# A change to a kernel

A Trainium2 kernel in Tile. Each change is traced through the code before it is run; then its result is given, and at the end why.

## The inputs

From the reference program:

~~~python
D_MODEL = 1024
BATCH = 1
SEQ = 256
DEPTH = 1
MEM_LEN = 256
EPS = 1e-6
M_HEADS = 4
M_DV = D_MODEL // 8
M_DQK = M_DV // 2
M_CONV = 4
M_CHUNK = 64
A_HEADS = 8
A_KV_HEADS = 2
A_DH = 64
WINDOW = 128
A_BLOCK = 128
X_HEADS = 4
X_DH = D_MODEL // X_HEADS
P_HEADS = 8
P_NKEYS = 128
P_EXPERTS = P_NKEYS * P_NKEYS
P_KEY_DIM = 128
P_TOPK = 16
P_TOKEN_BLOCK = 128
IN_SIZES = (M_HEADS * M_DQK, M_HEADS * M_DQK, M_HEADS * M_DV, M_HEADS * M_DV, M_HEADS, M_HEADS,
            A_HEADS * A_DH, A_KV_HEADS * A_DH, A_KV_HEADS * A_DH)
P_IN = sum(IN_SIZES)
MIX_WIDTH = M_HEADS * M_DV + A_HEADS * A_DH
PLE_DIM = 256
GLA_HEADS = 4
GLA_DK = D_MODEL // 8
GLA_DV = D_MODEL // 4
GLA_GATE_RANK = 16
GLA_GATE_TAU = 16.0
GLA_CHUNK = 64
MOBA_HEADS = 8
MOBA_DH = D_MODEL // 8
MOBA_BLOCK = 256
MOBA_TOPK = 3
MOBA_QCHUNK = 32
D_FF = 4 * D_MODEL
N_IN = sum(IN_SPLITS)
_drawn_inputs = setup_inputs
def setup_inputs(seed=0):
    out = dict(first_inputs(seed))
    for name, value in second_inputs(seed + 1).items():
        if name != "x":
            out[name + "_2"] = value
    return out
def setup_inputs(seed=0):
    import zlib
    import numpy as np
    out = dict(_drawn_inputs(seed))
    spreads = {}
    factors = {'g_mix': 3.775,
     'conv_b': 5.956,
     'b_igate': 200.0,
     'g_mhead': 7.543,
     'sinks': 6.415,
     'g_cross': 8.0,
     'g_mem': 8.0,
     'g_ffn': 8.0,
     'w_pq': 3.794,
     'sub_keys1': 3.843,
     'sub_keys2': 3.874,
     'expert_down': 4.24,
     'expert_up': 3.765,
     'g_final': 2.697,
     'norm_mix_2': 3.126,
     'gla_gate_b_2': 7.831,
     'gla_out_norm_2': 7.355,
     'moba_q_norm_2': 8.0,
     'moba_k_norm_2': 8.0,
     'norm_ple_2': 200.0,
     'norm_mlp_2': 8.0,
     'p_2': 6.369,
     'w_ple_gate_2': 8.0,
     'w_ple_2': 6.352}
    for name, (base, spread) in spreads.items():
        noise = np.random.default_rng([zlib.crc32(name.encode()), seed]).standard_normal(out[name].shape)
        drawn = base * np.exp(spread * noise) if base else spread * noise
        out[name] = __import__('jax').numpy.asarray(drawn.astype(out[name].dtype))
    for name, factor in factors.items():
        out[name] = (out[name] * factor).astype(out[name].dtype)
    return out
~~~

## The kernel

This version passes the check below. Parts that the changes do not touch are left out, as marked.

~~~python
from contextlib import ExitStack
import numpy as np
import concourse.bass as bass
import concourse.tile as tile
from concourse import mybir
from concourse._compat import with_exitstack
import concourse._compat as _compat
def _quiet(msg, *args, **kwargs):
    pass
_compat.warn_once_per_call_stack = _quiet
_compat.log.warn_once_per_call_stack = _quiet
FT = mybir.dt.float32
FR = mybir.dt.float32r
I32 = mybir.dt.int32
F16 = mybir.dt.float16
U32 = mybir.dt.uint32
AF = mybir.ActivationFunctionType
OP = mybir.AluOpType
AX = mybir.AxisListType
PSUM = bass.MemoryType.PSUM
EPS = 1e-6
NEG = -1.0e30
COLS = {}
_n = 0
for _name, _w in (("g_mix", 8), ("g_mem", 8), ("g_cross", 8), ("g_ffn", 8), ("g_final", 8), ("norm_mix", 8),
                  ("norm_mlp", 8), ("norm_ple", 8), ("conv_w", 16), ("conv_b", 4), ("gate_b", 4)):
    COLS[_name] = (_n, _n + _w)
    _n += _w
NCOL = _n
ROWS = {}
_n = 0
for _name, _w in (("b_if", 8), ("sinks", 8), ("g_mhead", 512), ("out_norm", 1024), ("k_norm", 128), ("q_norm", 128)):
    ROWS[_name] = (_n, _n + _w)
    _n += _w
NROW = _n
CHUNKS = {}
_n = 0
for _name, _w in (("avg", 3), ("aq", 4), ("mk", 2), ("mq", 2), ("mv", 4), ("mo", 4), ("xk", 8), ("xv", 8),
                  ("wo", 8), ("xq", 8), ("xo", 8), ("pq", 16), ("lr", 1), ("gk", 4), ("gq", 4), ("gv", 8), ("bk", 8),
                  ("bq", 8), ("bv", 8), ("gr", 8), ("ga", 8), ("gb", 8), ("wa", 8), ("wb", 8), ("wo2", 8), ("up", 32),
                  ("dn", 32), ("ple", 2), ("pg", 8)):
    CHUNKS[_name] = (_n, _n + _w)
    _n += _w
NCHUNK = _n
FIRST = ("mv", "aq:3-4", "avg", "aq:0-3", "mk", "mq", "mo", "xk")
SECOND = ("bk", "bq", "lr", "gv:4-8", "gk:0-3", "bv:4-8", "gk:3-4", "gq", "gv:0-4", "bv:0-4", "gr", "ga", "gb")
ORDER = FIRST + ("wo", "xv:0-4", "xq", "xv:4-8", "xo", "pq", "DOWN", "UP") + SECOND + (
    "wb", "wa", "wo2", "up", "dn", "ple", "pg")
GATE = 32768.0
PAUSES = {("norm0", 1): 1, ("mlstm", 12): 1, ("window", 0): 1, ("window", 3): 2, ("norms", 0): 1, ("norms", 2): 1,
          ("along", 1): 2, ("stream", 0): 1, ("stream", 1): -3, ("stream", 2): -2, ("stream", 4): 1, ("stream", 5): 1,
          ("keys", 0): 1, ("keys", 1): 1, ("keys", 2): 3, ("keys", 3): 1, ("keys", 4): 2, ("queries", 1): 3,
          ("gla", 8): 1, ("gla_out", 2): 1}
PLAN = {"mv0": ("AV",), "aq0": ("AG",), "aq1": ("AV",), "mk0": ("AG",), "wo3": ("AV", "AG"), "wo6": ("AG",),
        "down52": ("AV",), "upw0": ("AV", "AG"), "upw122": ("AG",), "bk1": ("AV",),
        "bq3": ("AG", "AG", "AV"), "bq5": ("AG",), "gk0": ("AV", "AV", "AG"), "gk2": ("AV",), "bv1": ("VG", "AG"),
        "wb0": ("AV", "AG"), "wa0": ("AG",), "wa7": ("AG", "AG", "AV"), "wo23": ("AV", "AV", "AG"), "wo26": ("AG",),
        "up0": ("AV",), "up3": ("AG",), "up5": ("AV", "AV", "AG"), "dn21": ("AV", "AG")}
def chunks(s):
    name, _, part = s.partition(":")
    a, b = CHUNKS[name]
    return [(name, i) for i in (range(*map(int, part.split("-"))) if part else range(b - a))]
class Stream:
    def __init__(self, nc, raw, split, order, depth, ahead):
        self.nc, self.raw, self.split = nc, raw, split
        self.order, self.depth, self.ahead = order, depth, ahead
        self.loaded = self.cut = self.taken = 0
        self.raws, self.parts = {}, {}
        self.plan, self.pattern = {}, ()
    @staticmethod
    def halves(c):
        return (slice(0, 512), slice(512, 1024)) if c == 0 else (slice(0, 1024),)
    def load(self, upto):
        while self.loaded < min(upto, len(self.order)):
            t = self.raw.tile([128, 1024], FT, tag="raw", name="raw")
            for o in self.halves(self.loaded):
                self.nc.sync.dma_start(t[:, o], self.order[self.loaded][1][:, o])
            self.raws[self.loaded] = t
            self.loaded += 1
    def cut_upto(self, upto):
        while self.cut < min(upto, len(self.order)):
            self.load(self.cut + self.depth)
            c = self.cut
            raw = self.raws.pop(c)
            hi = self.split.tile([128, 1024], FR, tag="hi", name="hi")
            lo = self.split.tile([128, 1024], FR, tag="lo", name="lo")
            self.pattern = self.plan.get(self.order[c][0], self.pattern)
            first, second = self.pattern[c % len(self.pattern)]
            for o in self.halves(c):
                if first == "V":
                    self.nc.vector.tensor_copy(hi[:, o], raw[:, o])
                else:
                    self.nc.scalar.copy(hi[:, o], raw[:, o])
                (self.nc.vector if second == "V" else self.nc.gpsimd).tensor_tensor(lo[:, o], raw[:, o], hi[:, o],
                                                                                   op=OP.subtract)
            self.parts[c] = (hi, lo)
            self.cut += 1
    def take(self, name, kept=0):
        assert self.order[self.taken][0] == name, (self.order[self.taken][0], name)
        self.cut_upto(self.taken + self.ahead - kept)
        c = self.taken
        self.taken += 1
        return self.parts.pop(c)
class Chains:
    def __init__(self):
        self.out, self.live = set(), {}
        self.gate, self.held = None, []
    def start(self, name, gen, key=None):
        self.live[name] = [gen, 0, -1, key or name]
    def _step(self, name):
        ch = self.live[name]
        try:
            ch[1] = next(ch[0])
            ch[2] += 1
            if isinstance(ch[1], str):
                ch[1] = (ch[1],)
            if not isinstance(ch[1], tuple):
                ch[1] = max(1, ch[1] + PAUSES.get((ch[3], ch[2]), 0))
        except StopIteration:
            del self.live[name]
            self.out.add(name)
    def evac(self, name, fns):
        self.held.append((name, fns))
        self.flush()
        self.tick()
    def flush(self):
        while self.held and self.gate not in self.live:
            name, fns = self.held.pop(0)
            for fn in fns:
                fn()
            self.out.add(name)
    def tick(self):
        for name in list(self.live):
            ch = self.live[name]
            if isinstance(ch[1], tuple):
                if not self.out.issuperset(ch[1]):
                    continue
                ch[1] = PAUSES.get((ch[3], ch[2]), 0) + 1
            if ch[1] > 1:
                ch[1] -= 1
                continue
            self._step(name)
        self.flush()
    def finish(self, name):
        while name in self.live:
            w = self.live[name][1]
            assert not isinstance(w, tuple) or self.out.issuperset(w), (name, w)
            self._step(name)
        self.flush()
@with_exitstack
def block_kernel(ctx, tc, xT, memT, pT, wst, dwn, upw, keysT, gate_w2, cols, rows, out):
    nc = tc.nc
    V, A, G, T = nc.vector, nc.scalar, nc.gpsimd, nc.tensor
    ctx.enter_context(tc.manual_schedule())
    const = ctx.enter_context(tc.tile_pool(name="const", bufs=1))
    rawp = ctx.enter_context(tc.tile_pool(name="rawp", bufs=4))
    splitp = ctx.enter_context(tc.tile_pool(name="splitp", bufs=3))
    resid = ctx.enter_context(tc.tile_pool(name="resid", bufs=1))
# ... lines 159 to 171 left out
    ones = const.tile([128, 128], FT)
    V.memset(ones, 1.0)
    hT = resid.tile([128, 8, 256], FT)
    XH = resid.tile([128, 8, 256], FR)
    XL = resid.tile([128, 8, 256], FR)
    colt = const.tile([128, NCOL], FT)
    nc.scalar.dma_start(colt, cols)
    xv_ = xT.rearrange("(k p) t -> p k t", p=128)
    for i in range(4):
        nc.sync.dma_start(hT[:, 2 * i:2 * i + 2], xv_[:, 2 * i:2 * i + 2])
        ws.load(i + 1)
    jp = const.tile([128, 128], FT)
    G.iota(jp, pattern=[[1, 128]], base=0, channel_multiplier=-1, allow_small_or_imprecise_dtypes=True)
    iota = const.tile([128, 128], FT)
    G.iota(iota, pattern=[[1, 128]], base=0, channel_multiplier=0, allow_small_or_imprecise_dtypes=True)
    iota2 = const.tile([128, 128, 2], F16)
    V.tensor_copy(iota2, iota[:, :, None].to_broadcast([128, 128, 2]))
    ident = const.tile([128, 128], FT)
    V.tensor_scalar(ident, jp, 0.0, None, op0=OP.is_equal)
    gfm = const.tile([128, 8], FT)
    warmed = const.tile([128, 8], FT)
    rn = const.tile([128, 4], FT)
    nwm = const.tile([128, 16], FT)
    nwi = const.tile([128, 16], I32)
    nww = const.tile([128, 16], FT)
    nwh = const.tile([128, 16], FT)
    acc = resid.tile([128, 256], FT)
    Rb = resid.tile([128, 256], FT)
    def col(name, i=0):
        a, _ = COLS[name]
        return colt[:, a + i:a + i + 1]
    def bank(pool, tag, **kw):
        return pool.tile([128, 512], FT, tag=tag, name=tag, bufs={"mm": 5, "at": 3}[tag], **kw)
    def rsqrt(y, a, scale):
        m = nwm[:, 0:a.shape[1]]
        V.tensor_scalar(m, a, scale, EPS, op0=OP.mult, op1=OP.add)
        newton(y, m)
    def newton(y, m):
        n = m.shape[1]
        i, w, h = nwi[:, 0:n], nww[:, 0:n], nwh[:, 0:n]
        V.tensor_scalar(i, m.bitcast(I32), 1, None, op0=OP.logical_shift_right)
        V.tensor_scalar(h, m, -0.5, None, op0=OP.mult)
        V.tensor_scalar(y.bitcast(I32), i, -1.0, float(0x5F3759DF), op0=OP.mult, op1=OP.add)
        cs = [slice(k, k + 1) for k in range(n)] if n <= 2 else [slice(0, n)]
        for _ in range(3):
            if n > 2:
                V.tensor_tensor(w, y, y, op=OP.mult)
            for c in cs:
                if n > 2:
                    V.tensor_tensor(w, w, h, op=OP.mult)
                else:
                    V.scalar_tensor_tensor(w[:, c], y[:, c], h[:, c], y[:, c], op0=OP.mult, op1=OP.mult)
            for c in cs:
                V.scalar_tensor_tensor(y[:, c], w[:, c], 1.5, y[:, c], op0=OP.add, op1=OP.mult)
    def parts(n, src, g, hi, lo):
        A.activation(hi[:, n], src[:, n], AF.Copy, scale=g)
        V.scalar_tensor_tensor(lo[:, n], src[:, n], g, hi[:, n], op0=OP.mult, op1=OP.subtract)
    def prep(n, src, g, hi, lo, sq):
        parts(n, src, g, hi, lo)
        if n == 0:
            A.activation(acc, src[:, n], AF.Square)
        else:
            q = sq.tile([128, 256], FT, tag="sq", name="sq", bufs=2)
            A.activation(q, src[:, n], AF.Square)
            V.tensor_tensor(acc, acc, q, op=OP.add)
    def spread(pool, tag, nat, dst, tmp):
        ps = bank(pool, tag)[:, 0:256]
        for tb in range(2):
            T.matmul(ps[:, tb * 128:tb * 128 + 128], lhsT=ones, rhs=tmp[:, tb], start=True, stop=True)
        A.copy(dst, ps)
    def norm_chain(pool, tag, work, nat, dst, total=None, gap=1):
        yield 0
        total = acc if total is None else total
        ps = bank(pool, tag)
        for tb in range(2):
            T.matmul(ps[:, tb:tb + 1], lhsT=total[:, tb * 128:tb * 128 + 128], rhs=ones[:, 0:1], start=True, stop=True)
        rsqrt(nat, ps[:, 0:2], 1.0 / 1024)
        dg = work.tile([128, 2, 128], FT, tag="dg", name="dg")
        for tb in range(2):
            V.tensor_scalar(dg[:, tb], ident, nat[:, tb:tb + 1], None, op0=OP.mult)
        yield gap
        spread(pool, tag, nat, dst, dg)
    def mm3(ps, wh, wl, xh, xl, start, stop):
        T.matmul(ps, lhsT=wh, rhs=xh, start=start, stop=False)
        T.matmul(ps, lhsT=wh, rhs=xl, start=False, stop=False)
        T.matmul(ps, lhsT=wl, rhs=xh, start=False, stop=stop)
    def unit_T(pool, name, xs, evac, ks=range(8), needs=()):
        for c in needs:
            ch.finish(c)
        wh, wl = ws.take(name)
        ps = bank(pool, "mm")[:, :256]
        for i, kd in enumerate(ks):
            mm3(ps, wh[:, kd * 128:kd * 128 + 128], wl[:, kd * 128:kd * 128 + 128], xs[0][:, kd], xs[1][:, kd],
                i == 0, i == 7)
        ch.evac(name, [lambda: evac(ps)])
    def pair_T(pool, units, xs, at=6):
        took = [(ws.take(name, k), bank(pool, "mm")[:, :256]) for k, (name, _) in enumerate(units)]
        for ks in (range(at), range(at, 8)):
            for (wh, wl), ps in took:
                for kd in ks:
                    mm3(ps, wh[:, kd * 128:kd * 128 + 128], wl[:, kd * 128:kd * 128 + 128], xs[0][:, kd], xs[1][:, kd],
                        kd == 0, kd == 7)
        for (name, evac), (_, ps) in zip(units, took):
            ch.evac(name, [lambda evac=evac, ps=ps: evac(ps)])
    def unit_N(pool, names, xs, evac, n=512, needs=()):
        for c in needs:
            ch.finish(c)
        pss = [bank(pool, "mm")[:, :n] for _ in range(2)]
        per = 1024 // n
        for c, name in enumerate(names):
            wh, wl = ws.take(name)
            for kd in range(c * per, min(c * per + per, 8)):
                k = kd - c * per
                for tb in range(2):
                    xh, xl = (x[:, kd, tb * 128:tb * 128 + 128] for x in xs)
                    h, l = (w[:, k * n:k * n + n] for w in (wh, wl))
                    T.matmul(pss[tb], lhsT=xh, rhs=h, start=kd == 0, stop=False)
                    T.matmul(pss[tb], lhsT=xh, rhs=l, start=False, stop=False)
                    T.matmul(pss[tb], lhsT=xl, rhs=h, start=False, stop=kd == 7)
            if c < len(names) - 1:
                ch.tick()
        ch.evac(names[-1], [lambda tb=tb: evac(tb, pss[tb]) for tb in range(2)])
    def cut(hi, lo, src):
        A.copy(hi, src)
        V.tensor_tensor(lo, src, hi, op=OP.subtract)
    def times(dst):
        return lambda ps: V.tensor_tensor(dst, ps, Rb, op=OP.mult)
    def add_and_prep(n, gname, work):
        def evac(ps):
            V.tensor_tensor(hT[:, n], ps, hT[:, n], op=OP.add)
            prep(n, hT, col(gname, n), XH, XL, work)
        return evac
    xs = (XH, XL)
    with ExitStack() as es:
        wk = es.enter_context(tc.tile_pool(name="wk", bufs=1))
        psA = es.enter_context(tc.tile_pool(name="psA", bufs=4, space=PSUM))
        rowt = wk.tile([128, 528], FT)
        warm = bank(psA, "at")
        for i in range(14):
            T.matmul(warm[:, 0:128], lhsT=ones, rhs=ones, start=True, stop=True)
        A.activation(warmed, ones[:, 0:8], AF.Copy, scale=ones[:, 0:1])
        G.tensor_tensor(gfm, colt[:, COLS["g_final"][0]:COLS["g_final"][1]],
                        colt[:, COLS["norm_mix"][0]:COLS["norm_mix"][1]], op=OP.mult)
        tri = wk.tile([128, 128], FT)
        G.tensor_scalar(tri, jp, 0.0, None, op0=OP.is_ge)
        maskA = wk.tile([128, 384], FT)
        G.tensor_scalar(maskA[:, 0:128], jp, 0.0, NEG, op0=OP.is_gt, op1=OP.mult)
        G.tensor_scalar(maskA[:, 128:256], jp, 0.0, NEG, op0=OP.is_le, op1=OP.mult)
        G.tensor_copy(maskA[:, 256:384], maskA[:, 0:128])
        sel = wk.tile([4, 4, 128], FT)
        G.tensor_copy(sel, ident[0:4, 0:4, None].to_broadcast([4, 4, 128]))
        memt = wk.tile([128, 8, 256], FT, tag="t8", name="memt")
        for i in range(4):
            for n in (2 * i, 2 * i + 1):
                A.activation(XH[:, n], hT[:, n], AF.Copy, scale=col("g_mix", n))
            if i < 3:
                ws.cut_upto(i + 1)
            for n in (2 * i, 2 * i + 1):
                V.scalar_tensor_tensor(XL[:, n], hT[:, n], col("g_mix", n), XH[:, n], op0=OP.mult, op1=OP.subtract)
        rx = rn[:, 0:2]
        def first_norm():
            yield 1
            nc.scalar.dma_start(rowt, bass.AP(tensor=rows.tensor, offset=rows.offset, ap=[[0, 128], [1, 528]]))
            for i in range(4):
                k2 = slice(2 * i, 2 * i + 2)
                A.activation(memt[:, k2], hT[:, k2], AF.Square)
                if i > 0:
                    G.tensor_tensor(memt[:, 0:2], memt[:, 0:2], memt[:, k2], op=OP.add)
            G.tensor_tensor(acc, memt[:, 0], memt[:, 1], op=OP.add)
            yield 2
            yield from norm_chain(psA, "at", wk, rx, Rb)
        ch.start("norm", first_norm(), "norm0")
        memh = wk.tile([128, 8, 256], FR)
        meml = wk.tile([128, 8, 256], FR)
        accm = wk.tile([128, 256], FT)
        Rm = wk.tile([128, 256], FT)
        rm = wk.tile([128, 2], FT)
        def mem_chain():
            yield "mv3"
            nc.sync.dma_start(memt, memT.rearrange("(k p) t -> p k t", p=128))
            yield "avg2"
            for i in range(5):
                if i < 4:
                    for n in (2 * i, 2 * i + 1):
                        parts(n, memt, col("g_mem", n), memh, meml)
                if i > 0:
                    k2 = slice(2 * i - 2, 2 * i)
                    A.activation(memt[:, k2], memt[:, k2], AF.Square)
                    if i > 1:
                        G.tensor_tensor(memt[:, 0:2], memt[:, 0:2], memt[:, k2], op=OP.add)
                yield 1
            G.tensor_tensor(accm, memt[:, 0], memt[:, 1], op=OP.add)
            yield 1
            yield from norm_chain(psA, "at", wk, rm, Rm, total=accm, gap=2)
        ch.start("mem", mem_chain())
        av = wk.tile([128, 2, 128], FT)
        gz = wk.tile([128, 2, 8], FT)
        em = wk.tile([128, 2, 4], FT)
        rs = wk.tile([128, 2, 4], FT)
        m16 = wk.tile([128, 4096], FT, tag="m16", name="m16")
        E, W = (m16[:, o:o + 1536].rearrange("p (h s) -> p h s", h=4) for o in (0, 1536))
        n16 = wk.tile([128, 4116], FT, tag="n16", name="n16")
        cin = n16[:, 0:1036].rearrange("p (b t) -> p b t", b=4)
        num = n16[:, 1036:2068].rearrange("p (a h d) -> p a h d", a=2, h=4)
        gs, hm = (n16[:, o:o + 1024].rearrange("p (a d) -> p a d", a=2) for o in (2068, 3092))
        V.memset(cin[:, :, 0:3], 0.0)
        cv = m16[:, 3072:4096].rearrange("p (b t) -> p b t", b=4)
        v1 = wk.tile([128, 2, 4, 130], FT)
        G.memset(v1[:, :, :, 128:130], 1.0)
        mixh = wk.tile([128, 8, 256], FR, tag="mixh", name="mixh")
        mixl = wk.tile([128, 8, 256], FR, tag="mixl", name="mixl")
        def mlstm():
            yield "avg2"
            zf = gz[:, :, 4:8]
            lf = wk.tile([128, 2, 4], FT)
            tg = wk.tile([128, 2, 4], FT)
            bs = wk.tile([128, 2, 4], FT)
            V.scalar_tensor_tensor(tg, zf, -1.0, zf, op0=OP.mult, op1=OP.min)
            A.activation(tg, tg, AF.Exp)
            A.activation(tg, tg, AF.Ln, bias=1.0)
            V.scalar_tensor_tensor(lf, zf, 0.0, tg, op0=OP.min, op1=OP.subtract)
            yield 2
            bps = bank(psA, "at")
            T.matmul(bps[:, 0:4], lhsT=tri, rhs=lf[:, 0], start=True, stop=True)
            T.matmul(bps[:, 4:8], lhsT=ones, rhs=lf[:, 0], start=True, stop=False)
            T.matmul(bps[:, 4:8], lhsT=tri, rhs=lf[:, 1], start=False, stop=True)
            V.tensor_copy(bs, bps[:, 0:8].rearrange("p (a b) -> p a b", a=2))
            V.tensor_tensor(rs, gz[:, :, 0:4], bs, op=OP.subtract)
            yield 1
            rps = bank(psA, "at")
            for tb in range(2):
                T.transpose(rps[0:4, tb * 128:tb * 128 + 128], rs[:, tb], ident)
            rT = wk.tile([4, 256], FT)
            V.tensor_copy(rT, rps[0:4, 0:256])
            mT = wk.tile([4, 256], FT)
            V.tensor_tensor_scan(mT, rT, rT, 0.0, op0=OP.max, op1=OP.max)
            yield 1
            mps = bank(psA, "at")
            for tb in range(2):
                T.transpose(mps[:, tb * 4:tb * 4 + 4], mT[:, tb * 128:tb * 128 + 128], ident[0:4, 0:4])
            V.tensor_tensor(em, mps[:, 0:8].rearrange("p (a b) -> p a b", a=2), bs, op=OP.add)
            A.activation(em, em, AF.Exp, scale=-1.0)
            for hp in range(2):
                mb = bank(psA, "at")
                for i in range(2):
                    h = 2 * hp + i
                    T.matmul(mb[:, i * 256:i * 256 + 256], lhsT=sel[:, h], rhs=mT, start=True, stop=True)
                for i in range(2):
                    h = 2 * hp + i
                    V.tensor_scalar(E[:, h, 0:256], mb[:, i * 256:i * 256 + 256], rs[:, 0, h:h + 1], 0.0,
                                    op0=OP.subtract, op1=OP.max)
                    V.tensor_scalar(E[:, h, 256:384], mb[:, i * 256 + 128:i * 256 + 256], rs[:, 1, h:h + 1], 0.0,
                                    op0=OP.subtract, op1=OP.max)
                yield 1
            A.activation(E, E, AF.Exp, scale=-1.0)
            for c0 in (0, 256):
                G.affine_select(E[:, :, c0:c0 + 128], E[:, :, c0:c0 + 128], pattern=[[0, 4], [1, 128]],
                                compare_op=OP.is_ge, fill=0.0, base=0, channel_multiplier=-1)
            yield "mk0", "mk1", "mq0", "mq1"
# ... lines 431 to 445 left out
            den = wk.tile([128, 8], FT)
            ssq = wk.tile([128, 8], FT)
            rh = wk.tile([128, 8], FT)
            for tb in range(2):
                for hp in range(2):
# ... lines 451 to 461 left out
                    for i in range(2):
                        h = 2 * hp + i
                        scr = wk.tile([128, 128], FT, tag="scr", name="scr")
# ... lines 465 to 493 left out
        akT = wk.tile([128, 256], FT)
        akn = wk.tile([128, 2, 128], FT)
        aqT = wk.tile([128, 4, 256], FT)
        spans = ((0, 128), (128, 384))
        def window():
            sA = wk.tile([128, 8, 384], FT, tag="t12", name="sA")
            mxA = wk.tile([128, 8, 2], FT)
            esk = wk.tile([128, 8, 2], FT)
            smA = wk.tile([128, 8, 2], FT)
# ... lines 503 to 541 left out
            for b in range(6):
# ... lines 543 to 548 left out
                if 0 < b < 5:
# ... lines 550 to 555 left out
                    o = outs[b - 1] = wk.tile([128, 2, 128], FT, tag="oW", name="oW")
# ... lines 557 to 559 left out
                if b < 4:
                    for h in (b, b + 4):
# ... lines 562 to 564 left out
                        pas[h] = wk.tile([128, 384], FT, tag="pA", name="pA", bufs=2)
                        A.copy(pas[h], tp)
        def ev_avg(tb, ps):
            A.activation(av[:, tb], ps[:, 0:128], AF.Copy, scale=rx[:, tb:tb + 1])
            A.activation(akn[:, tb], ps[:, 136:264], AF.Copy, scale=rx[:, tb:tb + 1])
            V.scalar_tensor_tensor(gz[:, tb], ps[:, 128:136], rx[:, tb:tb + 1], rowt[:, 0:8], op0=OP.mult, op1=OP.add)
        def ev_conv(ps, b):
            V.tensor_tensor(cin[:, b, 3:259], ps, Rb, op=OP.mult)
            c0 = COLS["conv_w"][0] + 4 * b
            V.tensor_scalar(cv[:, b], cin[:, b, 0:256], colt[:, c0:c0 + 1], col("conv_b", b), op0=OP.mult, op1=OP.add)
            for j in range(1, 4):
                V.scalar_tensor_tensor(cv[:, b], cin[:, b, j:j + 256], colt[:, c0 + j:c0 + j + 1], cv[:, b],
                                       op0=OP.mult, op1=OP.add)
        def ev_mo(tb, ps):
            A.activation(gs[:, tb], ps, AF.Sigmoid, scale=rx[:, tb:tb + 1])
            G.tensor_tensor(gs[:, tb], gs[:, tb], rowt[:, 16:528], op=OP.mult)
        ch.start("window", window())
        ch.start("mlstm", mlstm())
        kxh = wk.tile([128, 8, 256], FR)
        kxl = wk.tile([128, 8, 256], FR, tag="t8", name="kxl")
        def split_times(hi, lo, by, eng):
            def evac(ps):
                q = wk.tile([128, 256], FT, tag="sq", name="sq", bufs=2)
                V.tensor_tensor(q, ps, by, op=OP.mult)
                A.copy(hi, q)
                eng.tensor_tensor(lo, q, hi, op=OP.subtract)
            return evac
        vx = wk.tile([128, 2, 2, 1024], FR)
        def unit_first(name, i):
            key = f"{name}{i}"
            if name == "mv":
                unit_N(psA, [f"mv{k}" for k in range(4)], xs,
                       lambda tb, ps: A.activation(v1[:, tb, :, 0:128], ps.rearrange("p (h d) -> p h d", h=4), AF.Copy,
                                                   scale=rx[:, tb:tb + 1]))
            elif name == "mo":
                unit_N(psA, [f"mo{k}" for k in range(4)], xs, ev_mo)
# ... lines 601 to 606 left out
            else:
                unit_T(psA, key, (memh, meml), split_times(kxh[:, i], kxl[:, i], Rm, G), needs=("mem",))
        for s in FIRST:
            for name, i in chunks(s):
                if i == 0 or name not in ("mv", "mo", "avg"):
                    unit_first(name, i)
        for n in range(8):
            unit_T(psA, f"wo{n}", (mixh, mixl), add_and_prep(n, "g_cross", wk), ks=(4, 5, 6, 7, 0, 1, 2, 3),
                   needs=("window", "mlstm"))
        qx = wk.tile([128, 2, 8, 256], FR, tag="n16", name="qx")
        oh = wk.tile([128, 8, 256], FR, tag="mixh", name="oh")
        ol = wk.tile([128, 8, 256], FR, tag="mixl", name="ol")
        P = wk.tile([128, 4, 2, 256], FT, tag="t12", name="P")
        PT = wk.tile([128, 2, 4, 2, 256], FR, tag="m16", name="PT")
        def cross():
            mx = wk.tile([128, 4, 2], FT)
            sm = wk.tile([128, 4, 2], FT)
# ... lines 624 to 650 left out
            for h in range(4):
# ... lines 652 to 658 left out
                cut(oh[:, 2 * h:2 * h + 2], ol[:, 2 * h:2 * h + 2], ps.rearrange("p (a t) -> p a t", a=2))
        ch.start("norm", norm_chain(psA, "at", wk, rn[:, 2:4], Rb), "norm1")
        ch.start("cross", cross())
        def unit_xv(g):
            def ev(tb, ps):
                hi, lo = (vx[:, k, tb, g * 512:g * 512 + 512] for k in range(2))
                A.activation(hi, ps, AF.Copy, scale=rm[:, tb:tb + 1])
                V.scalar_tensor_tensor(lo, ps, rm[:, tb:tb + 1], hi, op0=OP.mult, op1=OP.subtract)
            unit_N(psA, [f"xv{g * 4 + i}" for i in range(4)], (memh, meml), ev)
        unit_xv(0)
        for n in range(8):
            unit_T(psA, f"xq{n}", xs, split_times(qx[:, 0, n], qx[:, 1, n], Rb, V))
        unit_xv(1)
        for n in range(8):
            unit_T(psA, f"xo{n}", (oh, ol), add_and_prep(n, "g_ffn", wk), needs=("cross",))
    with ExitStack() as es:
        big = es.enter_context(tc.tile_pool(name="big", bufs=1))
        eD = es.enter_context(ExitStack())
        psD = eD.enter_context(tc.tile_pool(name="psD", bufs=4, space=PSUM))
        cb = big.tile([128, 128, 256], FT)
        eT = big.tile([128, 2, 256], F16)
        gT = big.tile([128, 2, 256], F16)
# ... lines 681 to 683 left out
        def carve(shape, dt=FT):
            nonlocal base
            n = int(np.prod(shape[1:]))
            ap = flat[:, base:base + n]
            base += n
            if dt is not FT:
                ap = ap.bitcast(dt)
            if len(shape) == 3:
                ap = ap.rearrange("p (a b) -> p a b", a=shape[1])
            elif len(shape) == 4:
                ap = ap.rearrange("p (a b c) -> p a b c", a=shape[1], b=shape[2])
            return ap
# ... lines 696 to 713 left out
        class _Dg:
            @staticmethod
            def tile(*a, **k):
                return dgt
        ch.start("norm", norm_chain(psD, "at", _Dg, rn[:, 0:2], Rb), "norm2")
        pair_T(psD, [(f"pq{n}", times(qh[:, n])) for n in range(2)], xs)
        for n in range(2, 16):
            unit_T(psD, f"pq{n}", xs, times(qh[:, n]))
        def scores(tb, q4):
            ps = bank(psD, "at")
            for i in range(4):
                hh = q4 * 4 + i
                T.matmul(ps[:, i * 128:i * 128 + 128], lhsT=qh[:, hh, tb * 128:tb * 128 + 128], rhs=kt[:, hh % 2],
                         start=True, stop=True)
            return ps
        held = {}
        for n in range(10):
            if n < 8:
                V.scalar_tensor_tensor(xn[:, n], hT[:, n], col("g_ffn", n), Rb, op0=OP.mult, op1=OP.mult)
                A.copy(XH[:, n], xn[:, n])
                held[n] = scores(n // 4, n % 4)
# ... lines 735 to 739 left out
        def top16(vals, idx, src, scratch):
            V.max(vals[:, 0:8], src)
            V.max_index(idx[:, 0:8], vals[:, 0:8], src)
            V.match_replace(scratch, vals[:, 0:8], src, -3.0e38)
            V.max(vals[:, 8:16], scratch)
            V.max_index(idx[:, 8:16], vals[:, 8:16], scratch)
# ... lines 746 to 788 left out
        def hots(t, o, part):
            def of(x):
                return x[:, t:t + 8].rearrange("p (a s) -> p a s", s=2)[:, :, None, :].to_broadcast(pairs)
            keys = iota2[:, None].to_broadcast(pairs)
            if part == 0:
                V.tensor_tensor(o[:, 0], of(eT[:, 0]), keys, op=OP.is_equal)
                V.tensor_tensor(o[:, 1], of(eT[:, 1]), keys, op=OP.is_equal)
            else:
                V.tensor_tensor(o[:, 2], o[:, 1], of(gT[:, 1]), op=OP.mult)
                V.tensor_tensor(o[:, 1], o[:, 1], of(gT[:, 0]), op=OP.mult)
        def gating():
            yield "routing"
            ready = {}
            def make(t, part):
                if part == 0:
                    ready[t] = big.tile([128, 3, 4, 128, 2], F16, tag="hots", name="hots", bufs=2)
                hots(t, ready[t], part)
# ... lines 806 to 827 left out
        def ev_down(ps, j):
            t = front["t"]
            if t < 256:
                A.activation(cb[:, j, t:256], ps[:, t:256], AF.Gelu)
            if t > 0:
                A.activation(ps[:, 0:t], ps[:, 0:t], AF.Gelu)
                V.tensor_tensor(cb[:, j, 0:t], ps[:, 0:t], cb[:, j, 0:t], op=OP.mult)
            front["j"] = j + 1
# ... lines 836 to 841 left out
        def coef(j):
            hi, lo = (big.tile([128, 256], FR, tag="ring", name="ring", bufs=8) for _ in range(2))
            A.activation(hi, cb[:, j], AF.Copy, scale=1.0 / GATE)
            V.scalar_tensor_tensor(lo, cb[:, j], 1.0 / GATE, hi, op0=OP.mult, op1=OP.subtract)
            coefs[j] = hi, lo
        eD.close()
        psB = ctx.enter_context(tc.tile_pool(name="psB", bufs=4, space=PSUM))
# ... lines 849 to 851 left out
        def up(j, w, n):
            o = sums[n // 2][:, (n % 2) * 256:(n % 2) * 256 + 256]
            wh, wl = (x[:, n * 128:n * 128 + 128] for x in w)
            ch, cl = coefs[j]
            T.matmul(o, lhsT=wh, rhs=ch, start=j == 0 and n % 2 == 0, stop=False)
            T.matmul(o, lhsT=wh, rhs=cl, start=False, stop=False)
            T.matmul(o, lhsT=wl, rhs=ch, start=False, stop=j == 127 and n % 2 == 1)
# ... lines 859 to 864 left out
        sq1, sq2 = (flat[:, o:o + 2048].rearrange("p (k t) -> p k t", k=8) for o in (0, 2048))
        def total(i):
            V.tensor_tensor(sq1[:, 0:2], sq1[:, 0:2], sq1[:, 2 * i:2 * i + 2], op=OP.add)
            G.tensor_tensor(sq2[:, 0:2], sq2[:, 0:2], sq2[:, 2 * i:2 * i + 2], op=OP.add)
        def square(i):
            k2 = slice(2 * i, 2 * i + 2)
            A.activation(sq1[:, k2], hT[:, k2], AF.Square)
# ... lines 872 to 890 left out
    with ExitStack() as es:
        wk = es.enter_context(tc.tile_pool(name="wk2", bufs=1))
        psA = psB
        R1 = wk.tile([128, 256], FT)
        rowt = wk.tile([128, 1280], FT)
        w2 = wk.tile([16, 512], FT)
        rr = wk.tile([128, 2], FT)
        m1 = wk.tile([128, 2], FT)
        dg = wk.tile([128, 2, 128], FT, tag="dg", name="dg")
        def norms():
            yield 2
            for n in range(8):
                A.activation(sq2[:, n], hT[:, n], AF.Square, scale=col("g_final", n))
            for i in range(1, 4):
                total(i)
            V.tensor_tensor(sq1[:, 0], sq1[:, 0], sq1[:, 1], op=OP.add)
            G.tensor_tensor(sq2[:, 0], sq2[:, 0], sq2[:, 1], op=OP.add)
# ... lines 908 to 920 left out
            yield 1
        def along():
            yield "norms"
            yield 1
            spread(psA, "at", rr, Rb, dg)
        def stream():
            yield "along"
            yield 2
            r1 = rn[:, 0:2]
# ... lines 930 to 935 left out
            for n in range(8):
                V.scalar_tensor_tensor(hT[:, n], hT[:, n], col("g_final", n), R1, op0=OP.mult, op1=OP.mult)
                if n % 2:
                    yield 1
        ch.gate = "norms"
        ch.start("norms", norms())
        ch.start("along", along())
        ch.start("stream", stream())
        rst = wk.tile([128, 16, 64], FT, tag="t12", name="rst")
        amask = wk.tile([128, 2, 128], U32)
        tq = wk.tile([128, 128], FT)
        kg = wk.tile([128, 128], FT)
        lrT = wk.tile([16, 256], FT)
        gl = wk.tile([128, 4, 4, 256], FT, tag="t16a", name="gl")
        z, B, ex, gkT = gl[:, 0], gl[:, 1], gl[:, 2], gl[:, 3]
        gm = wk.tile([128, 4, 4, 256], FT, tag="t16b", name="gm")
# ... lines 952 to 957 left out
        qn = wk.tile([128, 2, 1024], FT, tag="t8a", name="qn")
        q2 = wk.tile([128, 4, 128], FT)
        og = wk.tile([128, 2, 2, 1024], FT, tag="t16d", name="og")
        on, gr = og[:, 0], og[:, 1]
        rA = wk.tile([128, 8], FT)
        ssq = wk.tile([128, 8], FT)
        kn = wk.tile([128, 2, 1024], FT, tag="t8b", name="kn")
        qk = wk.tile([128, 2, 8, 256], FT, tag="t16c", name="qk")
        qT, kT = qk[:, 0], qk[:, 1]
        ssk = wk.tile([128, 16], FT)
        rk = wk.tile([128, 16], FT)
        rq = wk.tile([128, 16], FT)
        state = {}
        def gla():
# ... lines 972 to 992 left out
            dec = wk.tile([128, 4, 4], FT)
# ... lines 994 to 1015 left out
            S = wk.tile([128, 4, 256], FT, tag="t12", name="S")
# ... lines 1017 to 1034 left out
            for h in range(4):
# ... lines 1036 to 1041 left out
                for tb in range(2):
                    scr = wk.tile([128, 256], FT, tag="scr", name="scr")
# ... lines 1044 to 1046 left out
            rsqrt(rA, ssq, 1.0 / 256)
        def keys():
            yield "bk3", "bk7"
            V.tensor_tensor(kg, rowt[:, 1024:1152], rowt[:, 1152:1280], op=OP.mult)
            rsqrt(rk, ssk, 1.0 / 128)
            for q in range(4):
                for h in (2 * q, 2 * q + 1):
                    for tb in range(2):
                        kk = kn[:, tb, h * 128:h * 128 + 128]
                        V.scalar_tensor_tensor(kk, kk, rk[:, tb * 8 + h:tb * 8 + h + 1], kg, op0=OP.mult, op1=OP.mult)
                yield 1
                turn(kT, kn, q)
        dmask = wk.tile([128, 128], FT)
        def setup():
            yield "norms"
            yield 1
            nc.scalar.dma_start(w2, gate_w2)
            nc.scalar.dma_start(rowt, bass.AP(tensor=rows.tensor, offset=rows.offset + 528, ap=[[0, 128], [1, 1280]]))
            G.memset(rst, 1.0)
            G.memset(rst[:, :, 0:1], 0.0)
            G.memset(aT, 0.0)
            V.tensor_scalar(tq, jp, 0.0, None, op0=OP.is_ge)
            V.tensor_copy(amask, tq[:, None, :].to_broadcast([128, 2, 128]))
            V.tensor_scalar(dmask, jp, 0.0, NEG, op0=OP.is_gt, op1=OP.mult)
        ssp = wk.tile([128, 16], FT)
        def squares_of(dst, src, tb, g):
            for h in range(4 * g, 4 * g + 4):
                x = src[:, tb, h * 128:h * 128 + 128]
                scr = wk.tile([128, 256], FT, tag="scr2", name="scr2")
                V.scalar_tensor_tensor(scr[:, 0:128], x, 1.0, x, op0=OP.mult, op1=OP.mult,
                                       accum_out=dst[:, tb * 8 + h:tb * 8 + h + 1])
        def turn(dst, src, q):
            ps = bank(psA, "at")
            for i in range(2):
                for tb in range(2):
                    h = 2 * q + i
                    T.transpose(ps[:, i * 256 + tb * 128:i * 256 + tb * 128 + 128], src[:, tb, h * 128:h * 128 + 128],
                                ident)
            A.copy(dst[:, 2 * q:2 * q + 2], ps.rearrange("p (a t) -> p a t", a=2))
        def queries():
            for q in range(4):
                if q % 2 == 0:
                    yield f"bq{3 + 2 * q}"
                yield 1
                turn(qT, qn, q)
            rsqrt(rq, ssp, 1.0 / 128)
            V.tensor_scalar(rq, rq, 128.0 ** -0.5, None, op0=OP.mult)
        sB = wk.tile([128, 8, 384], FT, name="sB")
        mxB = wk.tile([128, 8, 2], FT)
        smB = wk.tile([128, 8, 2], FT)
        def scores():
            yield "queries"
            yield "keys"
            for h in range(9):
                if h < 8:
                    bias = wk.tile([128, 256], FT, tag="bias", name="bias", bufs=2)
# ... lines 1103 to 1121 left out
        def moba():
# ... lines 1123 to 1125 left out
            oB = wk.tile([128, 2, 8, 256], FR, tag="t16a", name="oB")
            state["oB"] = oB
            pbs = {}
            for h in range(9):
# ... lines 1130 to 1139 left out
                if h < 8:
# ... lines 1141 to 1144 left out
                    pbs[h] = wk.tile([128, 384], FT, tag="pB", name="pB", bufs=2)
                    A.copy(pbs[h], tp)
                    yield 1
        def gla_out():
            yield "gr3", "gr7"
            yield "gla"
            oA = wk.tile([128, 2, 8, 256], FR, tag="t16b", name="oA")
            state["oA"] = oA
            for h in range(4):
# ... lines 1154 to 1163 left out
                cut(oA[:, 0, 2 * h:2 * h + 2], oA[:, 1, 2 * h:2 * h + 2], ps.rearrange("p (a t) -> p a t", a=2))
        def nat(dst, g):
            return lambda tb, ps: A.activation(dst[:, tb, g * 512:g * 512 + 512], ps, AF.Copy, scale=rr[:, tb:tb + 1])
        def ev_heads(tb, ps, g, dst, sums):
            A.activation(dst[:, tb, g * 512:g * 512 + 512], ps, AF.Copy, scale=rr[:, tb:tb + 1])
            squares_of(sums, dst, tb, g)
        def ev_gr(tb, ps, g):
            r = gr[:, tb, g * 512:g * 512 + 512]
            A.activation(r, ps, AF.Silu, scale=rr[:, tb:tb + 1])
            G.tensor_tensor(r, r, rowt[:, g * 512:g * 512 + 512], op=OP.mult)
        for gen in (setup, gla, keys, queries, scores, moba, gla_out):
            ch.start(gen.__name__, gen())
        def ev_gate(ps, dst):
            V.tensor_tensor(dst, ps, Rb, op=OP.mult)
            A.activation(dst, dst, AF.Sigmoid)
        def late(name, after, tag, shape):
            if name not in state:
                ch.finish(after)
                state[name] = wk.tile(shape, FT, tag=tag, name=name)
            return state[name]
        for s in SECOND:
            for name, i in chunks(s):
                key, g = f"{name}{i}", i // 4
                if name in ("bk", "bq", "bv", "gv", "gr"):
# ... lines 1188 to 1195 left out
                    elif name == "gv":
                        ev = nat(late("gv", "queries", "t8a", [128, 2, 1024]), g)
                    else:
                        ev = nat(late("bv", "keys", "t8b", [128, 2, 1024]), g)
                    unit_N(psA, [f"{name}{i + k}" for k in range(4)], xs, ev)
                    continue
                ch.finish("along")
                if name == "lr":
                    ev = lambda ps: V.tensor_tensor(lrT, ps[0:16], Rb[0:16], op=OP.mult)
                elif name in ("gk", "gq"):
                    ev = times((gkT if name == "gk" else qd)[:, i])
# ... lines 1207 to 1214 left out
        for n in range(8):
            unit_T(psA, f"wb{n}", (oB[:, 0], oB[:, 1]),
                   lambda ps, n=n: V.tensor_tensor(sgb[:, n], ps, sgb[:, n], op=OP.mult))
        ch.finish("gla_out")
        oA = state["oA"]
        def ev_wa(ps, n):
            V.tensor_tensor(sga[:, n], ps, sga[:, n], op=OP.mult)
            V.tensor_tensor(sga[:, n], sga[:, n], sgb[:, n], op=OP.add)
            A.copy(XH[:, n], sga[:, n])
            V.tensor_tensor(XL[:, n], sga[:, n], XH[:, n], op=OP.subtract)
        for n in range(8):
            unit_T(psA, f"wa{n}", (oA[:, 0], oA[:, 1]), lambda ps, n=n: ev_wa(ps, n))
        ch.finish("stream")
        ch.gate = "norm"
        YH, YL = XH, XL
        MH = wk.tile([128, 8, 256], FR, tag="t8a", name="MH")
        ML = wk.tile([128, 8, 256], FR, tag="t8b", name="ML")
        def ev_wo2(ps, n):
            V.tensor_tensor(hT[:, n], ps, hT[:, n], op=OP.add)
            prep(n, hT, col("norm_mlp", n), MH, ML, wk)
# ... lines 1235 to 1237 left out
        u = [wk.tile([128, 2, 8, 256], FR, tag=t, name="u") for t in ("t16a", "t16b", "t16c", "t16d")]
        def ev_up(ps, n):
            r = wk.tile([128, 256], FT, tag="r", name="r", bufs=3)
            s_ = wk.tile([128, 256], FT, tag="s", name="s", bufs=2)
            hi, lo = u[n // 8][:, 0, n % 8], u[n // 8][:, 1, n % 8]
            V.scalar_tensor_tensor(r, ps, 0.0, Rb, op0=OP.max, op1=OP.mult)
            A.activation(hi, r, AF.Square)
            V.tensor_tensor(s_, r, r, op=OP.mult)
            G.tensor_tensor(lo, s_, hi, op=OP.subtract)
        ch.start("norm", norm_chain(psA, "at", wk, rn[:, 0:2], Rb), "norm3")
        pair_T(psA, [(f"up{n}", lambda ps, n=n: ev_up(ps, n)) for n in range(2)], (MH, ML))
        for n in range(2, 32):
            unit_T(psA, f"up{n}", (MH, ML), lambda ps, n=n: ev_up(ps, n))
        pc = wk.tile([128, 4, 256], FR, tag="t8b", name="pc")
        ph, pl, pt = pc[:, 0:2], pc[:, 2:4], sB[:, 0:2, 0:256]
        nc.scalar.dma_start(pt, pT.rearrange("(k p) t -> p k t", p=128))
        pw = wk.tile([128, 8, 256], FT, tag="t8a", name="pw")
        for n in range(8):
# ... lines 1256 to 1263 left out
            if n == 4:
                cut(ph, pl, pt)
        ch.start("norm", norm_chain(psA, "at", wk, rn[:, 0:2], Rb), "norm4")
        for c in range(2):
            wh, wl = ws.take(f"ple{c}")
# ... lines 1269 to 1276 left out
        def ev_pg(ps, n):
            r = wk.tile([128, 256], FT, tag="r", name="r", bufs=3)
            for o in (slice(0, 256),) if n < 7 else (slice(0, 128), slice(128, 256)):
                V.tensor_tensor(r[:, o], ps[:, o], Rb[:, o], op=OP.mult)
                A.activation(r[:, o], r[:, o], AF.Sigmoid)
            for o in (slice(0, 256),) if n < 7 else (slice(0, 128), slice(128, 256)):
                V.tensor_tensor(r[:, o], r[:, o], pw[:, n, o], op=OP.mult)
                V.tensor_tensor(hT[:, n, o], hT[:, n, o], r[:, o], op=OP.add)
                nc.sync.dma_start(outv[:, n, o], hT[:, n, o])
# ... lines 1286 to 1290 left out
    def put(name, a):
        lo, hi = CHUNKS[name]
        chunks[lo:hi] = a.reshape(hi - lo, 128, 1024)
    def t(w):
        k, n = w.shape
        return w.reshape(k // 1024, 8, 128, n // 128, 128).transpose(3, 0, 2, 1, 4)
    def n(w, width=512):
        per = 1024 // width
        return w.reshape(8 // per, per, 128, w.shape[1] // width, width).transpose(3, 0, 2, 1, 4)
# ... lines 1300 to 1336 left out
    def col(name, a):
        lo, hi = COLS[name]
        cols[:, lo:hi] = a
# ... lines 1340 to 1349 left out
    def c(a):
        return np.ascontiguousarray(a)
# ... lines 1352 to 1363 left out
def kernel(**inputs):
    import concourse.bacc as _bacc
    from concourse.bass_utils import run_bass_kernel_spmd as _run
    nc = _bacc.Bacc("TRN2", target_bir_lowering=False, num_devices=1, dynamic_dma_scratch_size=1024)
    arrays, args = {}, []
    for name, a in _pack({k: np.asarray(v) for k, v in inputs.items()}).items():
        arrays[f"in_{name}"] = a
        args.append(nc.dram_tensor(f"in_{name}", a.shape, mybir.dt.from_np(a.dtype), kind="ExternalInput").ap())
    args.append(nc.dram_tensor("out_0", (1024, 256), FT, kind="ExternalOutput").ap())
# ... lines 1373 to 1377 left out
~~~

## The check

Each version is built for the chip and then run in the instruction-level simulator with its race detector on. The run must end, and the outputs must be finite and agree with the reference within bounds. A version can fail by a data race, a semaphore race, a deadlock, NaN or inf, wrong values, a read of memory that it has not written, or a refusal by the build. The simulator fills memory that was never written with NaN and refuses most reads of bytes that still belong to an earlier tile. Tile gives a tile its slot at its first write; tiles of one tag take their slots in the order in which the code first writes them, while other ready work may be reordered; a deadlock over slots is found when the kernel is built. The race detector takes semaphore waits and drains, with what follows from them, as order. Queue order serves between TensorE's matmuls and transposes, except in the row-tile case below; on another engine it does not order a compute instruction's write after an earlier compute instruction's read, whatever the distance. It also counts as data races, when nothing orders them, two engines on one PSUM bank and 32-partition quadrant, reads included; two matmuls from different row tiles of one tiling mode into one bank and quadrant; and two Pool instructions in which different Q7 cores both read or both write the same 16 partitions, the cores being counted from each operand's start partition. A wait on an engine's compute instruction covers its earlier compute instructions. Most reads of SBUF or PSUM bytes last written under another tensor's name are refused, padding included.

## Change 1, to the kernel above

~~~diff
--- before.py
+++ after.py
@@ -48,7 +48,7 @@
     "wb", "wa", "wo2", "up", "dn", "ple", "pg")
 GATE = 32768.0
 PAUSES = {("norm0", 1): 1, ("mlstm", 12): 1, ("window", 0): 1, ("window", 3): 2, ("norms", 0): 1, ("norms", 2): 1,
-          ("along", 1): 2, ("stream", 0): 1, ("stream", 1): -3, ("stream", 2): -2, ("stream", 4): 1, ("stream", 5): 1,
+          ("along", 1): 4, ("stream", 0): 1, ("stream", 1): -3, ("stream", 2): -2, ("stream", 4): 1, ("stream", 5): 1,
           ("keys", 0): 1, ("keys", 1): 1, ("keys", 2): 3, ("keys", 3): 1, ("keys", 4): 2, ("queries", 1): 3,
           ("gla", 8): 1, ("gla_out", 2): 1}
 PLAN = {"mv0": ("AV",), "aq0": ("AG",), "aq1": ("AV",), "mk0": ("AG",), "wo3": ("AV", "AG"), "wo6": ("AG",),
@@ -239,7 +239,7 @@
         for tb in range(2):
             T.matmul(ps[:, tb * 128:tb * 128 + 128], lhsT=ones, rhs=tmp[:, tb], start=True, stop=True)
         A.copy(dst, ps)
-    def norm_chain(pool, tag, work, nat, dst, total=None, gap=1):
+    def norm_chain(pool, tag, work, nat, dst, total=None, gap=3):
         yield 0
         total = acc if total is None else total
         ps = bank(pool, tag)
@@ -362,7 +362,7 @@
                 yield 1
             G.tensor_tensor(accm, memt[:, 0], memt[:, 1], op=OP.add)
             yield 1
-            yield from norm_chain(psA, "at", wk, rm, Rm, total=accm, gap=2)
+            yield from norm_chain(psA, "at", wk, rm, Rm, total=accm, gap=4)
         ch.start("mem", mem_chain())
         av = wk.tile([128, 2, 128], FT)
         gz = wk.tile([128, 2, 8], FT)
~~~

### Trace

1. Hunks, in order.
   - `PAUSES[("along", 1)]` goes from 2 to 4. The `along` chain's `spread` into `Rb` (one "at" bank) is emitted up to two ticks later.
   - `norm_chain`'s default `gap` goes from 1 to 3. For norm0 to norm4 the `spread` that fills `Rb` moves two ticks later. While the chain lives, "mm" banks of held evacuations may stay occupied.
   - `mem_chain` passes `gap=4` instead of 2, so `Rm` is written later.
   - No shape, pool or tag changes.

2. `along`. Can a reader of `Rb` be emitted before `spread(psA, "at", rr, Rb, dg)`? bk and bq come first in SECOND, and the printed evacuation forms for that group (`nat`, `ev_heads`) scale by `rr`. Before lr stands `ch.finish("along")`, which steps the chain whatever its counter. `stream` waits on "along" by name. Closed on those lines; the gate there is "norms", which this pause does not extend.

3. `mem_chain`. `Rm` is read by the xk evacuation, whose `needs=("mem",)` calls `ch.finish("mem")` before the unit. The gap does not matter there. xv reads `rm`, which is written in the same chain earlier still. Closed.

4. How the gap meets the gate. `evac` appends to `held`, calls `flush`, then `tick`. `flush` emits nothing while `self.gate` is live. The initial gate assignment lies in left-out lines, but the passing version fixes it: in norm2, `evac` for pq0 would otherwise emit `times(qh[:, 0])` before this norm's `spread`. For mv it would read `rx` before `rsqrt(nat, ...)` wrote it. So the gate is "norm". Each held evacuation keeps its "mm" bank, and `bank` gives that tag `bufs` 5.

5. norm3. Units up0, up1 (pair) then up2 on.
   - Tick 1 (up0) steps to `yield 0`, counter 1. Tick 2 (up1) emits `rsqrt` and `dg`, counter 3.
   - Tick 3 (up2) leaves 2, tick 4 (up3) leaves 1, tick 5 (up4) emits `spread` and flushes.
   - Held banks: up0 to up4, exactly 5. The sixth unit starts after the flush, so it fits.
   - norm2 with pq0 to pq4 counts the same.

6. norm1. `unit_xv(0)` takes 2 banks and gives 4 ticks: step, step (counter 3), 2, 1. xq0 takes the third bank, and its tick emits `spread`. Three held, fine. norm4's first units pass through left-out lines; pg alone would again reach 5 at most.

7. norm0, started under key "norm0" before FIRST = mv, aq3, avg, aq0...
   - mv is a `unit_N`: 2 banks, ticks after c0, c1, c2 and at evac.
   - t1: `yield 1`, counter 1. t2: squares, `yield 2` plus `("norm0", 1): 1` gives 3. t3: 2. t4 (mv evac, held): 1.
   - aq3 takes bank 3; t5 at its evac steps to `yield 0`, counter 1.
   - avg has three chunks. `ev_avg(tb, ps)` has the `unit_N` signature and reads columns to 264, and 1024 // 264 = 3 k-blocks per chunk. So it takes banks 4 and 5, with ticks after c0 and c1 and at evac. Its dispatch line is left out.
   - t6 (avg c0): `rsqrt`, `dg`, `yield gap`.

8. Old gap 1: t7 (avg c1) emits `spread`, the chain ends, and `flush` frees mv and aq3 before avg ends. New gap 3: t7 leaves 2, t8 (avg evac, held) leaves 1. The chain is still live with mv (2), aq3 (1), avg (2) held: all 5 banks.

9. Next comes aq0. Its `bank(pool, "mm")` is a sixth tile, first written by matmuls emitted before `ch.evac` for aq0, hence before t9, where `spread` and the flush come. Its slot needs one of the five held banks released. mv's release needs `A.activation(v1..., scale=rx)`, aq3's evacuation reads `Rb`, and these and avg's are emitted in the flush after `spread`.
   - Under `tc.manual_schedule()` with code order per engine, ACT has `A.copy(dst, ps)` of `spread` ahead of the mv and avg evacuations. That copy needs the `spread` matmuls, which stand on TensorE behind aq0's matmuls.
   - So aq0 waits for a held evacuation, that for the copy, the copy for `spread`, and `spread` for aq0: a cycle.

10. Could the scheduler hoist mv's evacuation, which needs only `rx`? That would free a bank. But `manual_schedule` suggests the written order is kept. Could the left-out aq branch call `ch.finish("norm")` first? Nothing printed shows it, and the gate mechanism exists to avoid that.

11. Weighing. Data ordering for `Rb` and `Rm` holds because the gate and the `finish` calls put readers after writers. The fault is the bank count at norm0: five held tiles, then a sixth write whose release follows it in order. The forecast is a slot deadlock found at build, at aq0; left-out dispatch lines are the remaining doubt.

Verdict before the run: it deadlocks (chance of passing: 8 in 100).

### Result

The version deadlocked.

~~~text
DeadlockException: Deadlock detected!
Tile mm_403 (needed by I-404, InstMatmult from kernel.py::255) is waiting for a slot of tag 'mm' (without tag= or offset=, a tile's tag is its name) of pool 'psA' (bufs=5); all of that tag's slots are held by mm_195, mm_196, mm_282, mm_307, mm_308.
Tile raw_482 (needed by I-483, InstDMACopy from kernel.py::77) is waiting for a slot of tag 'raw' (without tag= or offset=, a tile's tag is its name) of pool 'rawp' (bufs=4); all of that tag's slots are held by raw_355, raw_379, raw_397, raw_442.
If the tiles on a line above must be live at the same time, raise bufs= for their tag or give some of them another tag.
  line 1373, in kernel: with tile.TileContext(nc) as tc:
~~~

## Trying a fix

Steps 8 and 9 found it: mm_195 and mm_196 are mv's banks, mm_282 aq3's, mm_307 and mm_308 avg's; mm_403 is aq0's sixth. The new default `gap=3` set it off. The spread must come by t8; dropping norm0's extra pause tick keeps every lengthened gap.

~~~diff
--- before.py
+++ after.py
@@ -48,5 +48,5 @@
     "wb", "wa", "wo2", "up", "dn", "ple", "pg")
 GATE = 32768.0
-PAUSES = {("norm0", 1): 1, ("mlstm", 12): 1, ("window", 0): 1, ("window", 3): 2, ("norms", 0): 1, ("norms", 2): 1,
+PAUSES = {("norm0", 1): 0, ("mlstm", 12): 1, ("window", 0): 1, ("window", 3): 2, ("norms", 0): 1, ("norms", 2): 1,
           ("along", 1): 4, ("stream", 0): 1, ("stream", 1): -3, ("stream", 2): -2, ("stream", 4): 1, ("stream", 5): 1,
           ("keys", 0): 1, ("keys", 1): 1, ("keys", 2): 3, ("keys", 3): 1, ("keys", 4): 2, ("queries", 1): 3,
~~~

The counter after the squares becomes 2, so `yield 0` is reached at t4, `rsqrt` and `dg` at t5, and the spread at t8, the tick inside avg's `evac`. The flush there frees all five banks before aq0's first matmul is emitted. No spare bank remains at norm0, norm2 or norm3. Left-out tick counts around ple, and the later starts of the mem, window and mlstm chains, are the remaining risk. Chance of passing: 88 in 100.

The patched version passed the check.

The run confirms that ending norm0 one tick earlier lets the build order everything and that the outputs agree, though the patched version was not run on a chip. The patch cures the fault: each gap of the change stays, and one older pause tick of norm0 is given up. Which unit holds which bank still rests partly on left-out dispatch lines for avg and aq. No run tested the other hunks alone.

## Why change 1 failed

The rule is the check's slot rule: a tile gets its slot at its first write, and a slot of tag "mm" comes free only after the last use of its earlier tile. `Chains.flush` runs no held evacuation while the gate chain lives, so each held unit keeps its bank. Before the change, `gap=1` ended norm0's chain inside avg, and the flush there freed banks before aq0 asked.

On a chip. The build stops while the instructions are being ordered, so no program exists and nothing reaches a chip.

The trace in hindsight. Steps 7 to 9 decided it, and they hold: mv gives t1 to t4, aq3 gives t5, avg gives t6 to t8, and norm0's `spread` would have come at t9.

Step 4's gate value and the dispatch of avg and aq rest on left-out lines, and step 10 left two doubts: a hoisted mv evacuation, and a `finish("norm")` ahead of aq0. The failing build settles that neither rescued it. Step 5's count of exactly 5 for norm2 and norm3 agrees with the patched version, which passes with the default `gap=3` there.

To carry over. When a pause is lengthened in a chain that gates held evacuations, count in ticks how many PSUM banks are held until the chain ends at each of its uses, and compare that with `bufs` before the next unit's first matmul.
